# A change to a kernel

A Trainium2 kernel in raw Bass. Each change is traced through the code before it is run; then its result is given, and at the end why.

## The inputs

From the reference program:

~~~python
D_MODEL = 1024
BATCH = 1
SEQ = 1024
DEPTH = 2
GRID_W = 64
N_HEADS = 16
HEAD_DIM = D_MODEL // N_HEADS
NA_ROWS = 8
NA_COLS = 16
NA_QCOLS = NA_COLS
NA_KCOLS = 2 * NA_COLS
GQA_KV_HEADS = 4
GQA_GROUP = N_HEADS // GQA_KV_HEADS
Q_BLOCK = 128
ROPE_THETA = 10000.0
ROPE_PAIRS = HEAD_DIM // 4
N_GROUPS = 4
EXPERTS_PER_GROUP = 8
N_EXPERTS = N_GROUPS * EXPERTS_PER_GROUP
TOP_K = 2
D_EXPERT = D_MODEL // 2
MOE_BLOCK = 128
N_MIXERS = 2
N_NA_LAYERS = (DEPTH + 1) // 2
N_GQA_LAYERS = DEPTH // 2
DEEPNORM_ALPHA = (2 * DEPTH) ** 0.25
DEEPNORM_BETA = (8 * DEPTH) ** -0.25
ADA_INIT = 0.2
LN_EPS = 1e-5
RMS_EPS = 1e-6
DEPTH_2 = 1
CHUNK = 64
MLA_WIDTH = D_MODEL // 2
MLA_V_DIM = 64
MLA_HEADS = MLA_WIDTH // MLA_V_DIM
MLA_QK_NOPE = 64
MLA_QK_ROPE = 32
MLA_Q_RANK = D_MODEL // 4
MLA_KV_RANK = D_MODEL // 8
GDN_WIDTH = D_MODEL // 4
GDN_HEAD_DIM = 64
GDN_HEADS = GDN_WIDTH // GDN_HEAD_DIM
GDN_CONV = 4
POOL_WIDTH = D_MODEL - MLA_WIDTH - GDN_WIDTH
POOL_GROUPS = 4
def setup_inputs(seed=0):
    out = dict(first_inputs(seed))
    for name, value in second_inputs(seed + 1).items():
        if name != "x":
            out[name + "_2"] = value
    return out
def setup_inputs(seed=0):
    import zlib
    import numpy as np
    out = dict(_drawn_inputs(seed))
    spreads = {}
    factors = {'ada_b': 3.514,
     'na_rpb': 5.571,
     'gqa_q_norm': 8.0,
     'gqa_k_norm': 8.0,
     'moe_b_group': 5.332,
     'moe_b_expert': 4.68,
     'mla_q_norm_2': 8.0,
     'mla_kv_norm_2': 7.638,
     'gdn_a_log_2': 3.067,
     'gdn_out_norm_2': 19.689,
     'pool_scale_2': 10.57,
     'router_b_group_2': 28.07,
     'router_b_expert_2': 6.434}
    for name, (base, spread) in spreads.items():
        noise = np.random.default_rng([zlib.crc32(name.encode()), seed]).standard_normal(out[name].shape)
        drawn = base * np.exp(spread * noise) if base else spread * noise
        out[name] = __import__('jax').numpy.asarray(drawn.astype(out[name].dtype))
    for name, factor in factors.items():
        out[name] = (out[name] * factor).astype(out[name].dtype)
    return out
~~~

## The kernel

This version passes the check below. Parts that the changes do not touch are left out, as marked.

~~~python
import math
from contextlib import ExitStack
import numpy as np
import concourse.bass as bass
from concourse import mybir
P = 128
F32 = mybir.dt.float32
I32 = mybir.dt.int32
U32 = mybir.dt.uint32
ALU = mybir.AluOpType
ACT = mybir.ActivationFunctionType
AX = mybir.AxisListType
ds = bass.ds
S = 1024
D = 1024
TILES = S // P
GRID_W = 64
HEAD = 64
# ... lines 19 to 40 left out
    def sem(self, name):
        self.sems.append(self.nc.alloc_semaphore(f"{self.name}_{name}"))
        return self.sems[-1]
    def credit(self, pool, sems, source):
        spare = self.sb("spare", [1, 16])
        for sem in sems:
# ... lines 47 to 75 left out
def pair_attention(nc, name, qT, kT, v, oT, ident, ahead, *, heads, kv_heads):
    PAIRS, SHARE = heads // 2, heads // kv_heads
    UNITS, HALF = PAIRS * TILES, S // 2
    natural = oT.rearrange("p j (r g c) -> p j g r c", g=TILES, c=GRID_W // TILES)
    with Stage(nc, name) as st:
# ... lines 81 to 100 left out
        with st.block() as block:
# ... lines 102 to 107 left out
            def _(pe):
                def score(n):
                    j, t = n // TILES, n % TILES
                    for c in range(2):
                        for h in range(2):
                            half = slice(h * HEAD, (h + 1) * HEAD)
                            if c == 0 and n:
                                pe.wait_ge(p_ready, 2 * (n - 1) + h + 1)
                            last = pe.matmul(scores[h][:, c * HALF:(c + 1) * HALF], qT[half, j, t * P:(t + 1) * P],
                                             kT[half, 2 * j // SHARE, c * HALF:(c + 1) * HALF], start=True, stop=True)
# ... lines 118 to 156 left out
            def _(dve):
                def row_max(n):
                    dve.wait_ge(s_half, n + 1)
                    dve.tensor_reduce(parts[:, n % 2, 0:1], scores[0][:, 0:HALF], AX.X, ALU.max).then_inc(part_max, 1)
                    dve.wait_ge(s_ready, 2 * n + 1)
                    dve.tensor_reduce(parts[:, n % 2, 1:2], scores[0][:, HALF:], AX.X, ALU.max).then_inc(part_max, 1)
# ... lines 163 to 212 left out
def front(nc, name, a, w, mods, table, spread_table, keep, qT, kT, v, w_room):
    KC, CW, QW, RING, BANKS, LEAD = D // P, 512, 2048, 4, 4, 2
    QUARTERS = len(mods) * (6 * D // QW)
    STEPS, ITEMS = KC * (QUARTERS - 1), 48
    H, R, C = a["na_rpb"].shape[1:]
# ... lines 218 to 220 left out
    with Stage(nc, name) as st:
# ... lines 222 to 245 left out
        def quarter_of(q):
            weights, bias, which, dst = mods[q // 3]
            cols = slice(q % 3 * QW, (q % 3 + 1) * QW)
# ... lines 249 to 253 left out
        with st.block() as block:
# ... lines 255 to 310 left out
            def _(pe):
# ... lines 312 to 327 left out
                def by_channels(k, items):
                    pe.wait_ge(w0_in[k], 16)
                    pe.wait_ge(h_ready, k + 1)
                    for n in items:
# ... lines 332 to 378 left out
            def evacuate_item(eng, n, copy, scaled):
# ... lines 380 to 388 left out
                (scaled if c < 2 else copy)(dst, acc[n % BANKS][:, :]).then_inc(mm_cp[n % 2], 1)
# ... lines 390 to 403 left out
            def _(dve):
# ... lines 405 to 423 left out
                for k in range(KC):
                    pair = slice(2 * k, 2 * k + 2)
# ... lines 426 to 449 left out
def neighbour_pairs(nc, name, a, spread_table, qT, kT, v, flat, ident, raw, w_out, ahead, bias_room):
    H, PAIRS = 16, 8
    UNITS = PAIRS * TILES
    HALO = 3 * P
    with Stage(nc, name) as st:
# ... lines 455 to 480 left out
        with st.block() as block:
# ... lines 482 to 515 left out
            def _(pe):
                def score(n):
# ... lines 518 to 521 left out
                    for h in range(2):
                        half = slice(h * HEAD, (h + 1) * HEAD)
# ... lines 524 to 606 left out
            def _(act):
                copy = lambda o, i: act.activation(o, i, ACT.Copy)
                def exponentials(n):
                    cols = slice(0, keys(n)[1] * P)
# ... lines 611 to 630 left out
def last_norm(nc, name, x, given, alpha, x_out, pairs, gates, ident, x_room):
    HALF, DEEP = D // 2, 4
    with Stage(nc, name) as st:
# ... lines 634 to 642 left out
        scaled, y_done, z_done, summed, mean_done, warmed = (
            st.sem(n) for n in ("scaled", "y_done", "z_done", "summed", "mean_done", "warmed"))
        squared, eps_added, inv_done, root_done, centred, o_done = (
            st.sem(n) for n in ("squared", "eps_added", "inv_done", "root_done", "centred", "o_done"))
        with st.block() as block:
# ... lines 648 to 664 left out
            def _(pe):
                pe.wait_ge(scaled, 1)
                for t in range(TILES):
# ... lines 668 to 670 left out
                    for n in range(2):
                        for k, src in enumerate((first, second)):
                            last = pe.matmul(y[t % DEEP][:, n * HALF:(n + 1) * HALF], each[:, k, t], src[:, t, n * HALF:(n + 1) * HALF],
# ... lines 674 to 699 left out
            def _(dve):
# ... lines 701 to 715 left out
                def normed(t):
# ... lines 717 to 723 left out
                dve.tensor_tensor(each[:, :, :, :].rearrange("p k t q -> p (k t) q"), ident[:, :].unsqueeze(1).to_broadcast([P, 2 * TILES, P]),
                                  gates[:, :, :].rearrange("p k t -> p (k t)").unsqueeze(2).to_broadcast([P, 2 * TILES, P]), ALU.mult).then_inc(scaled, 1)
                for t in range(TILES + 2):
# ... lines 727 to 732 left out
                    if t >= 2:
                        normed(t - 2)
def norm_qkv(nc, name, x, given, alpha, x_out, pairs, gates, w, q_gain, k_gain, a, qT, kT, v, scale):
    KC, HALF, TURN, HQ, HK = D // P, D // 2, 2, 16, 4
    NH = HQ + HK
    W, QKW = w.shape[1], NH * HEAD
    GROUPS = W // 512
    FILLS = 5
    out_rows = x_out.rearrange("(r g c) n -> g r c n", g=TILES, c=GRID_W // TILES)
    with Stage(nc, name) as st:
        ident = a["kept_ident"]
        wt = st.sb("wt", [P, KC, W])
# ... lines 745 to 763 left out
        heads = lambda u: u.rearrange("p (h w) -> p h w", w=HEAD)
# ... lines 765 to 772 left out
        with st.block() as block:
# ... lines 774 to 841 left out
            def _(act):
# ... lines 843 to 854 left out
                def spread_qk(t):
                    cols = slice(t * P, (t + 1) * P)
# ... lines 857 to 923 left out
            def _(dve):
                step, shaped, turning = steps(dve, nv, 0), steps(dve, sd, 0), steps(dve, rv, 0)
                def combine(t):
# ... lines 927 to 931 left out
                    step(dve.bn_stats(bn[:, j, 0], z[:, j, 0:HALF]))
                    step(dve.bn_stats(bn[:, j, 1], z[:, j, HALF:]))
# ... lines 934 to 956 left out
                def rope(t):
                    u = qk[:, t % 2]
                    dve.wait_ge(squared, t + 1)
                    turning(dve.tensor_reduce(ms[:, :], heads(sq[:, :]), AX.X, ALU.add))
# ... lines 961 to 967 left out
                    for m, (h0, h1) in enumerate(parts):
                        last = dve.tensor_tensor(heads(u)[:, h0:h1], heads(u)[:, h0:h1], cos[:, m, t].unsqueeze(1).to_broadcast([P, h1 - h0, HEAD]), ALU.mult)
# ... lines 970 to 974 left out
                    dve.tensor_tensor(heads(out[:, 0:D]), heads(u)[:, 0:HQ], rn[:, 0:HQ].unsqueeze(2).to_broadcast([P, HQ, HEAD]), ALU.mult).then_inc(rope_done, 1)
                    for f in range(2):
                        last = dve.tensor_tensor(out[:, D:].rearrange("p (h f w) -> p h f w", f=2, w=HEAD)[:, :, f], heads(u)[:, HQ:],
                                                 rn[:, HQ:].unsqueeze(2).to_broadcast([P, HK, HEAD]), ALU.mult)
                    last.then_inc(rope_done, 1)
                def rope_last(m):
# ... lines 981 to 984 left out
                    last_step(dve.tensor_reduce(ms[:, h0:h1], heads(sq[:, h0 * HEAD:h1 * HEAD]), AX.X, ALU.add))
# ... lines 986 to 990 left out
                    last_step(dve.tensor_tensor(heads(u), heads(u), cos[:, m, LAST].unsqueeze(1).to_broadcast([P, h1 - h0, HEAD]), ALU.mult))
                    last_step(dve.tensor_tensor(u, u, turned_u, ALU.add))
                    dve.wait_ge(last_roots, m + 1)
                    if m == 0:
                        dve.wait_ge(turned, fills["qk", LAST - 1, 2] + 1)
                        dve.tensor_tensor(heads(out[:, 0:D]), heads(u), rn[:, 0:HQ].unsqueeze(2).to_broadcast([P, HQ, HEAD]), ALU.mult).then_inc(rope_done, 1)
                    else:
                        for f in range(2):
                            last = dve.tensor_tensor(out[:, D:].rearrange("p (h f w) -> p h f w", f=2, w=HEAD)[:, :, f], heads(u),
# ... lines 1000 to 1011 left out
def norm_mix(nc, name, x, given, alpha, x_out, pairs, gates, room, w, q_gain, kv_gain, w_uq, w_ukv, a, padded, qT, kT, v, scale, z_room):
    KC, HALF, TURN, MH, DK = D // P, D // 2, 2, 8, 96
    RQ, RKV, RR = 256, 128, 32
    LAT = RQ + RKV + RR
    W = w.shape[1]
    COLS = ((0, LAT), (LAT, LAT + 512), (LAT + 512, LAT + 1024), (LAT + 1024, W))
    GROUPS, UPS = len(COLS), 5
    proj = padded[GDN_TAPS - 1:, :]
    with Stage(nc, name) as st:
        ident = a["kept_ident"]
        wt = st.sb("wt", [P, KC, W])
# ... lines 1023 to 1031 left out
        pr, lat, latn, latT = st.sb("pr", [P, W - LAT]), spare.take([P, LAT]), st.sb("latn", [P, RQ + RKV + DK]), st.sb("latT", [P, 3, P])
# ... lines 1033 to 1053 left out
        with st.block() as block:
# ... lines 1055 to 1083 left out
            def _(pool):
                pool.memset(zero[:, :], 0.0).then_inc(zeroed, 1)
                pool.memset(latn[:, :], 0.0).then_inc(blank, 1)
                def spread_rope(t):
                    cols = slice(t * P, (t + 1) * P)
# ... lines 1089 to 1172 left out
            def _(act):
# ... lines 1174 to 1200 left out
                def spread_latents(t):
                    f = fills["lat", t, 0]
                    cols = slice(t * P, (t + 1) * P)
# ... lines 1204 to 1220 left out
                def keep_raised(t):
                    cols = slice(t * P, (t + 1) * P)
# ... lines 1223 to 1266 left out
            def _(dve):
                step, shaped, latent, turning = steps(dve, nv, 0), steps(dve, sd, 0), steps(dve, lv, 0), steps(dve, qv, 0)
                def combine(t):
# ... lines 1270 to 1274 left out
                    step(dve.bn_stats(bn[:, j, 0], z[:, j, 0:HALF]))
                    step(dve.bn_stats(bn[:, j, 1], z[:, j, HALF:]))
# ... lines 1277 to 1325 left out
def latent_attention(nc, name, qT, kT, v_dram, ident, ahead, *, heads, dk, taps, shifted, probs_room, held, keys):
    PAIRS = heads // 2
    UNITS = PAIRS * TILES
    TURN = 3
# ... lines 1330 to 1334 left out
    with Stage(nc, name) as st:
        v = st.sb("v", [P, TILES, heads * HEAD])
# ... lines 1337 to 1353 left out
        pre, mag, rel, lnp, gg, eb, beta, gc, kdf = (held["gates"][n] for n in GDN_GATES)
# ... lines 1355 to 1367 left out
        with st.block() as block:
# ... lines 1369 to 1452 left out
            def _(dve):
# ... lines 1454 to 1474 left out
                def gate_rates():
# ... lines 1476 to 1480 left out
                    setup(dve.reciprocal(beta[:, :, :], eb[:, :, :]))
# ... lines 1482 to 1484 left out
                def gate_decays():
                    dve.wait_ge(gate_p, 2)
                    setup(dve.tensor_tensor(flat(kdf), lasts, flat(gc), ALU.subtract))
# ... lines 1488 to 1554 left out
def out_norm(nc, name, weight_of, wr, given, x, alpha, x_out, h_out, keep, srcT, early, room, place=lambda k: k, x_room=None, z_room=None, x_tiles=TILES, side_room=None):
    KC, HALF, TURN = D // P, D // 2, 3
    R = wr.shape[2]
    gate, g, b, shift, scale = given
    with Stage(nc, name) as st:
# ... lines 1560 to 1571 left out
        SIDE = [slice(0, R), slice(P // 2, P // 2 + R)]
# ... lines 1573 to 1585 left out
        with st.block() as block:
# ... lines 1587 to 1609 left out
            def _(pe):
# ... lines 1611 to 1632 left out
                for t in range(TILES):
# ... lines 1634 to 1636 left out
                    for c, k in by_half if t == LAST else sorted(by_half, key=lambda v: v[1]):
                        last = pe.matmul(acc[t % 2][:, c * HALF:(c + 1) * HALF], srcT[:, place(k), t * P:(t + 1) * P],
                                         weight_of(k)[:, c * HALF:(c + 1) * HALF], start=k == 0, stop=k == KC - 1)
# ... lines 1640 to 1686 left out
            def _(dve):
# ... lines 1688 to 1700 left out
                def counted(t, c):
                    step(dve.bn_stats(bn[:, t % 2, c], z[:, t % 2, c * HALF:(c + 1) * HALF]))
                for t in range(TILES):
                    j = t % 2
                    if t == LAST:
                        if t in x_in:
                            dve.wait_ge(x_in[t], 16)
                        for c in range(2):
                            cols = slice(c * HALF, (c + 1) * HALF)
# ... lines 1710 to 1717 left out
                    else:
                        dve.wait_ge(mm_done, t + 1)
                        gated(t, slice(0, D))
# ... lines 1721 to 1723 left out
                        added(t, slice(0, D))
# ... lines 1725 to 1785 left out
        free, uses, before = [-1] * slots, [0] * slots, [None] * slots
# ... lines 1787 to 1797 left out
def mixture(nc, name, keep, bt, constants, h, wg, wu, wd, pairs, layer, row_table, gate_row, ahead, layout):
    F = wg.shape[-1]
    KC, FC = D // P, F // P
# ... lines 1801 to 1810 left out
    pins = slice(PINS[0], PINS[1] + 1, PINS[1] - PINS[0])
# ... lines 1812 to 1814 left out
    DEEP = 4 if layout.joint else 3
    ident, cst, raw, tok_id = (keep[n] for n in ("ident", "cst", "raw", "tok_id"))
    with Stage(nc, name) as st:
# ... lines 1818 to 1875 left out
        half = [slice(0, 4), slice(4, 8)]
# ... lines 1877 to 1886 left out
        def pieces(n):
            parts = layout.blocks[n][1]
            size = min(P if width == P else width & -width for _, _, width in parts)
            return [(r, slice(row + s, row + s + size)) for r, row, width in parts for s in range(0, width, size)]
# ... lines 1891 to 1899 left out
        def cols(e):
            return slice(e * 512, (e + 1) * 512)
        at = {}
        with st.block() as block:
# ... lines 1904 to 2185 left out
            def _(pe):
# ... lines 2187 to 2199 left out
                def list_pins():
                    for i in range(PINNED):
                        pe.wait_ge(d, at[f"pin{i}"])
                    for t in range(T):
                        for i in range(PINNED):
                            part = slice(i * HALF_P, (i + 1) * HALF_P)
# ... lines 2206 to 2399 left out
GDN_H = 4
GDN_W = GDN_H * HEAD
GDN_TAPS = 4
GDN_GATES = ("pre", "mag", "rel", "lnp", "gg", "eb", "beta", "gc", "kdf")
GDN_HELD = {"early": [11776], "z": [TILES, GDN_W], "square": [6, P], "small": [8, 64], "ab": [TILES, 2 * GDN_H], "al": [GDN_H], "dtb": [GDN_H], "og": [64]}
def gdn_loads(held, padded, first, first_ab, first_z, conv_w, a_log, dt_bias, out_gain, a):
    W, H = GDN_W, GDN_H
    early = held["early"]
    loads = [(held["ab"][:, :, :], rows(padded[GDN_TAPS - 1:, first_ab:first_ab + 2 * H])), (held["al"][:, :], a_log.partition_broadcast(P)),
             (held["dtb"][:, :], dt_bias.partition_broadcast(P)), (held["square"][:, :, :], a["gdn_square"]), (held["small"][:, :, :], a["gdn_small"]),
             (held["og"][:, :], out_gain.partition_broadcast(P)), (held["z"][:, :, :], rows(padded[GDN_TAPS - 1:, first_z:first_z + W]))]
    for s in range(GDN_TAPS):
        loads.append((early[:, 6144 + s * 3 * W:6144 + (s + 1) * 3 * W], conv_w[s].partition_broadcast(P)))
        for t in range(2):
            at = (t * GDN_TAPS + s) * 3 * W
            loads.append((early[:, at:at + 3 * W], padded[t * P + s:(t + 1) * P + s, first:first + 3 * W]))
# ... lines 2416 to 2420 left out
def gdn_views(held, flat):
    W = GDN_W
    early = held["early"]
    xt = early[:, 0:2 * GDN_TAPS * 3 * W].rearrange("p (j s n) -> p j s n", j=2, s=GDN_TAPS)
    cw = early[:, 6144:6144 + GDN_TAPS * 3 * W].rearrange("p (s n) -> p s n", s=GDN_TAPS)
    acc = early[:, 9216:9216 + 6 * W].rearrange("p (j n) -> p j n", j=2)
    homes = [flat[:, t * 3 * W:(t + 1) * 3 * W] for t in range(5)] + [acc[:, 0], acc[:, 1], xt[:, 1, 0]]
    return xt, cw, homes
def gdn(nc, name, padded, first, a, mixT, room, flat_room, held, past_keys, keys, dec, pooled, w_pool, ahead, kq_room):
    H, W = GDN_H, GDN_W
    G, STEPS = len(POOL_WINDOWS), TILES // 2
    HALF = TILES // 2
    LEVELS = 6
    N = 2 * TILES
    C = 64
    with Stage(nc, name) as st:
# ... lines 2437 to 2439 left out
        sq = early[:, 10752:10752 + 4 * W].rearrange("p (j n) -> p j n", j=2)
        UW = early[:, 0:4096].rearrange("p (n w) -> p n w", w=2 * C)
        MT = early[:, 4096:6144].rearrange("p (n w) -> p n w", w=C)
        QT = early[:, 6144:8192].rearrange("p (n w) -> p n w", w=C)
        states = early[:, 8192:10240].rearrange("p (n h w) -> p n h w", n=N, h=2)
        mid = past_keys[:, 0:6, :].rearrange("p h s -> p (h s)")
        qkv = mid[:, :].rearrange("p (t n) -> p t n", t=TILES)
        X, XT, tt = (mid[:, n * 2048:(n + 1) * 2048].rearrange("p (n w) -> p n w", w=C) for n in range(3))
        osq = mid[:, 0:2048].rearrange("p (t n) -> p t n", t=TILES)
        KQT = keys[:, 0:4096].rearrange("p (n w) -> p n w", w=2 * C)
        kT = keys[:, 4096:6144].rearrange("p (n w) -> p n w", w=P)
        e = [keys[:, n * 2048:(n + 1) * 2048].rearrange("p (n w) -> p n w", w=C) for n in range(2)]
        glI = keys[:, 4096:6144].rearrange("p (n h w) -> p n h w", n=N, h=2)
        kb = sb("kb", [P, TILES, W])
        res = kb
        qd = sb("qd", [P, TILES, W])
        VR, KQ = Room(flat_room).take([P, TILES * H, 2 * C]), kq_room.rearrange("p (n w) -> p n w", w=2 * C)
        dec, at = dec.rearrange("p (n w) -> p n w", w=C), past_keys[:, 6:8, :].rearrange("p h (n w) -> p (h n) w", w=C)
        diag = at
        CUM, LAST, SAME, MINUS, LAST0 = range(5)
        past = past_keys[:, :, :].rearrange("p h s -> p (h s)")
        pp = past[:, 2048:4096].rearrange("p (t n) -> p t n", t=TILES)
        band = past[:, 4096:5632].rearrange("p (d g s) -> p d g s", d=3, g=G)
        pw = past[:, 5632:5632 + G // 2 * C].rearrange("p (a n) -> p a n", n=C)
        psc = past[:, 5760:5760 + G // 2]
        pdT = past[:, 6144:7168].rearrange("p (j n) -> p j n", j=2)
        ident = a["kept_ident"]
        ident2, upper, masks = small[:, 0], small[:, 1], small[:, 2:]
        beta, gc, kdf = (held["gates"][n] for n in ("beta", "gc", "kdf"))
        eg, nbe = (sb(n, [P, TILES, H]) for n in ("eg", "nbe"))
        glx = early[:, 6144:6144 + 2 * TILES * H].rearrange("p (c n) -> p c n", c=2)
        spot = lambda n, size: room[:, :, :].rearrange("p t n -> p (t n)")[:, n * TILES * H:(n + size) * TILES * H].rearrange("p (t h) -> p t h", t=TILES)
        ms, inv, rn = (spot(2 * n, 2) for n in range(3))
        ms2, inv2, rn2 = (spot(n, 1) for n in range(6, 9))
        ps = st.ps("ps", [P, 8, 512])
# ... lines 2475 to 2480 stand in the diff
            pair(n) for n in ("e_ready", "t_done", "tt_ready", "x_done", "xt_done", "x_ready", "xt_ready"))
        uw_done, uw_v, uw_a, mq_done, mt_ready, qt_ready = (pair(n) for n in ("uw_done", "uw_v", "uw_a", "mq_done", "mt_ready", "qt_ready"))
        s_done, s_ready = pair("s_done"), pair("s_ready")
        kq_slot, mq_slot, b_done, within_done, qs_slot, inner_ready, o_ready = (
            st.sem(n) for n in ("kq_slot", "mq_slot", "b_done", "within_done", "qs_slot", "inner_ready", "o_ready"))
        res_turned = [st.sem(f"res_turned{f}") for f in range(2)]
        pool_in, ahead_in, pd_done, pd_cp, pm_done, pm_scaled = (
            st.sem(n) for n in ("pool_in", "ahead_in", "pd_done", "pd_cp", "pm_done", "pm_scaled"))
        o_done, o_sq, o_sum, o_inv, o_rn, o_scaled, out_ready = (
            st.sem(n) for n in ("o_done", "o_sq", "o_sum", "o_inv", "o_rn", "o_scaled", "out_ready"))
        flat = lambda v: v.rearrange("p t h -> p (t h)")
        wide = lambda v, n=C: v.unsqueeze(2).to_broadcast([P, v.shape[1], n])
        each = lambda v, n: v.unsqueeze(1).to_broadcast([P, n, C])
        heads = lambda v: v.rearrange("p t (h w) -> p t h w", w=C)
        per_head = lambda v, f: v[:, HALF * f:HALF * (f + 1)].unsqueeze(3).to_broadcast([P, HALF, H, C])
        items = lambda f: slice(16 * f, 16 * f + 16)
        by_head = lambda v: v.rearrange("p (t h) w -> p t h w", h=H)
        half = lambda c: slice(c * C, (c + 1) * C)
        def banks(b, n, w):
            return ps[:, b:b + n].rearrange("p b s -> p (b s)").rearrange("p (n w) -> p n w", w=w)
        T_BANK, X_BANK = (0, 2), (4, 6)
        TURN_BANK = {"k": ((0, 3), (6, 7)), "q": ((2, 5), (0, 3)), "kb": ((1, 4), (2, 1))}
        KQ_BANK = (4, 0)
        out_tiles = (0, 1, 4, 5), (2, 3, 6, 7)
        mix_part = lambda f, g: mixT[:, 2 * f + 1].rearrange("p (b a n) -> p b a n", b=2, a=2)[:, :, g]
        turned_bank = lambda f, g: 4 + g + 2 * f
        with st.block() as block:
            @block.sync
            def _(sp):
                after_uw, after_mt, after_mq = ahead
                sp.wait_ge(uw_done[1], 1)
# ... lines 2512 to 2522 left out
                sp.wait_ge(z_ready, 2)
                for dst, src in after_mq:
                    sp.dma_start(dst, src).then_inc(ahead_in, 16)
                sp.wait_ge(ahead_in, 16 * (len(after_uw) + len(after_mt) + len(after_mq)))
            @block.vector
            def _(dve):
                setup = steps(dve, su_v, 0)
                def negative_keys():
                    dve.wait_ge(su_a, 3)
                    setup(dve.scalar_tensor_tensor(nbe[:, :, :], eg[:, :, :], -1.0, beta[:, :, :], ALU.mult, ALU.mult))
                def last_decay(c):
                    dve.wait_ge(su_a, 3)
                    for hp in range(2):
                        part = glx[half(hp), c].rearrange("p (t g h) -> p t g h", t=TILES, g=2)[:, :, :, hp]
                        for g in range(2):
                            dve.tensor_tensor(glI[half(hp), c:N:2, g], small[half(hp), 0].unsqueeze(1).to_broadcast([C, TILES, C]),
                                              part[:, :, g].unsqueeze(2).to_broadcast([C, TILES, C]), ALU.mult).then_inc(gl_ready, 1)
                def sums(t):
                    if t:
                        dve.wait_ge(squared, t)
                    dve.tensor_reduce(ms[:, t], sq[:, t % 2].rearrange("p (h w) -> p h w", w=C), AX.X, ALU.add).then_inc(summed, 1)
                def normalise(f):
                    t = slice(HALF * f, HALF * f + HALF)
                    dve.wait_ge(summed, HALF * (f + 1))
                    dve.tensor_scalar(ms[:, t], ms[:, t], RMS_EPS, None, ALU.add).then_inc(inv_ready, 1)
                    dve.wait_ge(inv_ready, 2 * f + 1)
                    dve.reciprocal(inv[:, t], ms[:, t]).then_inc(inv_ready, 1)
                def norm_keys(f):
                    t = slice(HALF * f, HALF * f + HALF)
                    v = heads(qkv[:, t, 0:2 * W])
                    dve.wait_ge(rn_ready, 2 * f + 2)
# ... lines 2554 to 2571 stand in the diff
                        dve.wait_ge(dec_ready, 4)
                    dve.wait_ge(atqk_done, f + 1)
                    dve.tensor_tensor(at[:, it], banks(KQ_BANK[f], 4, P)[:, :, 0:C], dec[:, it], ALU.mult).then_inc(at_ready, 1)
                    dve.tensor_tensor(KQ[:, it, C:2 * C], banks(KQ_BANK[f], 4, P)[:, :, C:2 * C], dec[:, it], ALU.mult).then_inc(qk_ready, 1)
                def level_input(lv, f):
                    it = items(f)
                    dve.tensor_tensor(e[lv % 2][:, it], at[:, it], each(masks[:, lv], 16), ALU.mult).then_inc(e_ready[f], 1)
                for t in range(TILES):
                    sums(t)
                    if t % HALF == HALF - 1:
# ... lines 2582 to 2592 stand in the diff
                    level_input(0, f)
                for lv in range(LEVELS):
                    for f in range(2):
# ... lines 2596 to 2601 stand in the diff
                        else:
                            if lv < LEVELS - 1:
                                dve.wait_ge(x_done[f], lv)
                                dve.tensor_tensor(X[:, it], X[:, it], banks(X_BANK[f], 2, C), ALU.subtract).then_inc(x_ready[f], 1)
                            dve.wait_ge(xt_done[f], lv)
                            dve.tensor_tensor(XT[:, it], XT[:, it], banks(T_BANK[f], 2, C), ALU.subtract).then_inc(xt_ready[f], 1)
                        if lv + 1 < LEVELS:
                            level_input(lv + 1, f)
                    if 1 <= lv <= 2:
                        last_decay(lv - 1)
                for f in range(2):
                    dve.wait_ge(uw_done[f], 1)
                    for b in range(2):
                        n = 4 * f + b
                        dve.tensor_copy(UW[:, 4 * n:4 * n + 4].rearrange("p n w -> p (n w)"), ps[:, n]).then_inc(uw_v[f], 1)
                dve.wait_ge(gl_ready, 8)
                for f in range(2):
                    dve.wait_ge(mq_done[f], 1)
                    for m in range(2):
                        if m:
                            dve.wait_ge(qt_ready[f], 1)
                        b = 4 * f + 2 * m
                        dve.tensor_tensor(MT[:, 4 * b:4 * b + 8], banks(b, 2, P)[:, :, 0:C],
                                          glI[:, 2 * b:2 * b + 4].rearrange("p n h w -> p (n h) w"), ALU.add).then_inc(mt_ready[f], 1)
                for n in range(N - 1):
                    dve.wait_ge(s_done[0], n + 1)
                    dve.tensor_copy(states[:, n + 1, 0], ps[:, n % 2, 0:C]).then_inc(s_ready[0], 1)
                for g in range(2):
                    o = ps[:, 4 + g:8:2].rearrange("p b (n w) -> p b n w", w=C)
                    group = lambda v: v.rearrange("p (b a t) h -> p b a (t h)", b=2, a=2)[:, :, g]
                    wide_group = lambda v: v.rearrange("p (b a t) (h w) -> p b a (t h) w", b=2, a=2, w=C)[:, :, g]
                    dve.wait_ge(o_done, g + 1)
# ... lines 2634 to 2657 left out
            def _(act):
                setup = steps(act, su_a, 0)
                def spread_decays():
                    setup(act.activation(eg[:, :, :], gc[:, :, :], ACT.Exp))
                    setup(act.activation(kdf[:, :, :], kdf[:, :, :], ACT.Exp))
                    act.wait_ge(su_p, 1)
                    setup(act.activation(glx[:, :, :], ps[:, 2, 0:2 * TILES * H].rearrange("p (c n) -> p c n", c=2), ACT.Exp))
                def decays():
                    for b in range(4):
                        act.wait_ge(su_p, 2 + b)
                        act.activation(dec[:, 8 * b:8 * b + 8], banks(4 + b, 1, C), ACT.Exp).then_inc(dec_ready, 1)
                def roots(f):
                    t = slice(HALF * f, HALF * f + HALF)
                    act.wait_ge(inv_ready, 2 * f + 2)
                    act.activation(rn[:, t, 0:H], inv[:, t, 0:H], ACT.Sqrt, scale=1.0 / C).then_inc(rn_ready, 1)
                    act.activation(rn[:, t, H:2 * H], inv[:, t, H:2 * H], ACT.Sqrt).then_inc(rn_ready, 1)
                def copy_turns(f):
                    fills = [(kind, m) for kind in ("k", "q", "kb") for m in range(2)]
                    for i, (kind, m) in enumerate(fills):
                        k0, bank = 8 * f + 4 * m, TURN_BANK[kind][f][m]
                        act.wait_ge(turned, 6 * f + i + 1)
                        if kind == "k":
                            act.activation(kT[:, k0:k0 + 4].rearrange("p n w -> p (n w)"), ps[:, bank], ACT.Copy).then_inc(turns_copied, 1)
                        else:
                            part = slice(C, 2 * C) if kind == "q" else slice(0, C)
                            act.activation(KQT[:, 2 * k0:2 * k0 + 8, part], banks(bank, 1, C), ACT.Copy).then_inc(turns_copied, 1)
                def silu(t):
                    act.activation(qkv[:, t], homes[t], ACT.Silu).then_inc(silu_done, 1)
                    act.wait_ge(silu_done, t)
                    if t >= 2:
                        act.wait_ge(summed, t - 1)
                    act.activation(sq[:, t % 2], qkv[:, t, 0:2 * W], ACT.Square).then_inc(squared, 1)
                for t in range(1, TILES):
                    silu(t)
                roots(0)
                roots(1)
                spread_decays()
                decays()
                copy_turns(0)
                copy_turns(1)
                act.activation(z[:, :, :], z[:, :, :], ACT.Silu).then_inc(z_ready, 1)
                act.wait_ge(z_ready, 1)
                for lv in range(1, LEVELS):
                    for f in range(2):
                        act.wait_ge(t_done[f], lv + 1)
                        act.activation(tt[:, items(f)], banks(T_BANK[f], 2, C), ACT.Copy).then_inc(tt_ready[f], 1)
                for f in range(2):
                    act.wait_ge(uw_done[f], 1)
                    for b in range(2, 4):
                        n = 4 * f + b
                        act.activation(UW[:, 4 * n:4 * n + 4].rearrange("p n w -> p (n w)"), ps[:, n], ACT.Copy).then_inc(uw_a[f], 1)
                for f in range(2):
                    act.wait_ge(mq_done[f], 1)
                    for m in (1, 0):
                        if m == 0:
                            act.wait_ge(mt_ready[f], 1)
                        b = 4 * f + 2 * m
                        act.activation(QT[:, 4 * b:4 * b + 8], banks(b, 2, P)[:, :, C:2 * C], ACT.Copy).then_inc(qt_ready[f], 1)
                for n in range(N - 1):
                    act.wait_ge(s_done[1], n + 1)
                    act.activation(states[:, n + 1, 1], ps[:, 2 + n % 2, 0:C], ACT.Copy).then_inc(s_ready[1], 1)
                    if n % 4 == 3 or n == N - 2:
                        b = n // 4
                        act.wait_ge(within_done, 8 * (b + 1))
                        act.activation(res[:, 2 * b:2 * b + 2].rearrange("p t n -> p (t n)"), ps[:, 4 + b], ACT.Copy).then_inc(inner_ready, 1)
                def out_squares(g):
                    act.wait_ge(o_ready, 3 + 2 * g)
                    parts = lambda v: v.rearrange("p (b a t) n -> p b a (t n)", b=2, a=2)[:, :, g]
                    act.activation(parts(osq), parts(res), ACT.Square).then_inc(o_sq, 1)
                def out_roots(g):
                    group = lambda v: v.rearrange("p (b a t) h -> p b a (t h)", b=2, a=2)[:, :, g]
                    act.wait_ge(o_sum, 3 * g + 3)
                    act.activation(group(rn2), group(inv2), ACT.Sqrt).then_inc(o_rn, 1)
                def copy_means(u):
                    act.wait_ge(pd_done, u + 1)
                    if u >= 2:
                        act.wait_ge(pm_done, u - 1)
                    act.activation(pdT[:, u % 2], ps[:, u % 2], ACT.Copy).then_inc(pd_cp, 1)
                def scale_pooled(u):
                    act.wait_ge(pm_done, u + 1)
                    for j in range(G // 2):
                        last = act.activation(mixT[:, 5 + 2 * j, 2 * u * P:(2 * u + 2) * P], ps[:, 2 + u % 2, 2 * P * j:2 * P * (j + 1)],
                                              ACT.Copy, scale=psc[:, j:j + 1])
                    last.then_inc(pm_scaled, 1)
                out_squares(0)
                act.wait_ge(pool_in, 16 * 5)
                copy_means(0)
                copy_means(1)
                out_roots(0)
                scale_pooled(0)
                copy_means(2)
                scale_pooled(1)
                out_squares(1)
                copy_means(3)
                out_roots(1)
                scale_pooled(2)
                scale_pooled(3)
                for g in range(2):
                    act.wait_ge(res_turned[1], g + 1)
# ... lines 2757 to 2762 stand in the diff
                                   each(og[:, :], TILES * H), ALU.mult).then_inc(z_ready, 1)
            @block.tensor
            def _(pe):
                for c in range(2):
                    last = pe.matmul(ps[:, 2, c * TILES * H:(c + 1) * TILES * H], square[:, LAST0 + c], flat(gc[:, :, :]), start=True, stop=True)
                last.then_inc(su_p, 1)
                for b in range(4):
                    it = slice(8 * b, 8 * b + 8)
                    pe.matmul(ps[:, 4 + b], square[:, SAME], diag[:, it].rearrange("p n w -> p (n w)"), start=True, stop=False)
                    pe.matmul(ps[:, 4 + b], square[:, MINUS], wide(flat(gc[:, :, :])[:, it]), start=False, stop=False)
                    pe.matmul(ps[:, 4 + b], ident[:, :], each(upper, 8), start=False, stop=True).then_inc(su_p, 1)
                def turn(f):
                    pe.wait_ge(normed, f + 1)
                    if f:
                        pe.wait_ge(dec_ready, 4)
                    else:
                        pe.wait_ge(su_a, 3)
                    for kind, src in (("k", qkv[:, :, W:2 * W]), ("q", qkv[:, :, 0:W]), ("kb", kb[:, :, :])):
                        if kind == "q" and f == 0:
                            pe.wait_ge(dec_ready, 2)
                        if kind == "kb":
                            pe.wait_ge(kb_ready, f + 1)
                        for m in range(2):
                            if f and kind != "k":
                                pe.wait_ge(turns_copied, {"q": 1, "kb": 3}[kind] + (2 * m if kind == "kb" else m))
                            for i in range(4):
                                t, g = HALF * f + 2 * m + i // 2, i % 2
                                last = pe.transpose(ps[:, TURN_BANK[kind][f][m], i * P:(i + 1) * P], src[:, t, g * P:(g + 1) * P], ident[:, :])
                            last.then_inc(turned, 1)
                def scores(f):
                    pe.wait_ge(turns_copied, 12 if f else 8)
                    for slot in range(4):
                        if slot >= 2:
                            pe.wait_ge(kq_slot, 4 * f + slot - 1)
                        for g in range(2):
                            for c in range(2):
                                for hp in range(2):
                                    b = (slot + 2 * hp) % 4
                                    n = (HALF * f + b) * 2 + g
                                    h = 2 * g + hp
                                    last = pe.matmul(ps[half(c), KQ_BANK[f] + b, h * P:(h + 1) * P], kT[half(hp), n, half(c)], KQT[half(hp), 2 * n + c],
                                                     start=True, stop=True)
                        last.then_inc(kq_slot, 1)
                    pe.wait_ge(kq_slot, 4 * f + 4)
                    pe.sem_inc(atqk_done, 1)
                def product(f, base, left, right):
                    for i in range(16):
                        for c in range(2):
                            n = 16 * f + i
                            last = pe.matmul(ps[half(c), base + i // 8, i % 8 * C:(i % 8 + 1) * C], left[half(c), n],
                                             right[half(c)] if right is ident2 else right[half(c), n], start=True, stop=True)
                    return last
                turn(0)
                turn(1)
                scores(0)
                scores(1)
                pe.wait_ge(at_ready, 2)
                pe.wait_ge(qk_ready, 2)
                for lv in range(LEVELS):
                    for f in range(2):
                        pe.wait_ge(e_ready[f], lv + 1)
                        if lv:
                            pe.wait_ge(x_ready[f], lv)
                            pe.wait_ge(xt_ready[f], lv)
                        product(f, T_BANK[f], e[lv % 2], X if lv else ident2).then_inc(t_done[f], 1)
                    for f in range(2):
                        if lv:
                            pe.wait_ge(tt_ready[f], lv)
                            if lv < LEVELS - 1:
                                product(f, X_BANK[f], XT, tt).then_inc(x_done[f], 1)
# ... lines 2833 to 2839 stand in the diff
                            for c in range(2):
                                n = 16 * f + 4 * b + h
                                last = pe.matmul(ps[half(c), 4 * f + b, h * P:(h + 1) * P], XT[half(c), n], VR[half(c), n], start=True, stop=True)
                    last.then_inc(uw_done[f], 1)
                for f in range(2):
                    pe.wait_ge(uw_v[f], 2)
                    pe.wait_ge(uw_a[f], 2)
                    for slot in range(4):
                        if slot >= 2:
                            pe.wait_ge(mq_slot, 4 * f + slot - 1)
                        for g in range(2):
                            tiles = [(c, hp, HALF * f + (slot + 2 * c) % 4, 2 * g + hp) for hp in range(2) for c in range(2)]
                            for c, hp, t, h in tiles:
                                col = (2 * c + g) * P
                                pe.matmul(ps[half(hp), t, col:col + P], UW[half(c), 4 * t + h, C:2 * C], KQ[half(c), 4 * t + h], start=True, stop=False)
                            for c, hp, t, h in tiles:
                                col = (2 * c + g) * P
                                last = pe.matmul(ps[half(hp), t, col + C:col + P], qd[half(c), t, h * C:(h + 1) * C], ident2[half(c)],
                                                 start=False, stop=True)
                        last.then_inc(mq_slot, 1)
                    pe.wait_ge(mq_slot, 4 * f + 4)
                    pe.sem_inc(mq_done[f], 1)
                def written(n):
                    t, c = n // 2, n % 2
                    for g in range(2):
                        for hp in range(2):
                            h = 2 * g + hp
                            last = pe.matmul(ps[half(hp), 2 * g + n % 2, 0:C], KQ[half(c), 4 * t + h, 0:C], UW[half(c), 4 * t + h, 0:C],
                                             start=True, stop=n == 0)
                    last.then_inc(b_done, 1)
                inside = [(b, t2, h) for b in range(4) for t2 in range(2) for h in range(H)]
                def within(k):
                    b, t2, h = inside[k]
                    for c in range(2):
                        n = 4 * (2 * b + t2) + h
                        last = pe.matmul(ps[half(c), 4 + b, (4 * t2 + h) * C:(4 * t2 + h + 1) * C], KQ[half(c), n, C:2 * C], UW[half(c), n, 0:C],
# ... lines 2876 to 3037 left out
def stages(nc, a, out, keep):
# ... lines 3039 to 3081 left out
    with nc.sbuf_tensor("v1", [P, TILES, KVH * HEAD], F32) as v1:
        norm_qkv(nc, "n1", x1, behind, alpha, x2, shared["pairs"], keep["gates"], a["gqa_w_qkv"][0],
                 a["gqa_q_norm"][0], a["gqa_k_norm"][0], a, q1T, k1T, v1, HEAD ** -0.5)
        with nc.sbuf_tensor("o1T", [P, D // P, S], F32) as o1T:
            with nc.sbuf_tensor("w1", [P, D // P, D], F32) as w1:
                given, wr = norm_rows(lasting, R)
                pair_attention(nc, "gqa", q1T, k1T, v1, o1T, keep["ident"],
                               [(w1[:, :, :], a["gqa_w_o"][0].rearrange("(c p) n -> p c n", p=P))] +
                               norm_loads(given, wr, mod1, 2, a["ln_g"][1, 0], a["ln_b"][1, 0], mod1, 3, a["w_router"][1]), heads=16, kv_heads=KVH)
# ... lines 3091 to 3094 left out
    RQ, RKV, RR, MH, NOPE = 256, 128, 32, 8, 64
    AT_GDN = RQ + RKV + RR
# ... lines 3097 to 3104 left out
    with nc.sbuf_tensor("mixT", [P, D // P, S], F32) as mixT:
        k2 = spread[:, 0:8192].rearrange("p (h s) -> p h s", h=MH)
        if True:
# ... lines 3108 to 3110 left out
            with ExitStack() as around:
                past_values = Room(keep["flat"][:, 4096:])
                held = {n: past_values.take([P] + GDN_HELD[n]) for n in ("square", "small", "ab", "og")}
                held.update({n: around.enter_context(nc.sbuf_tensor(f"gdn_{n}", [P] + shape, F32)) for n, shape in GDN_HELD.items() if n not in held})
                held["gates"] = {n: around.enter_context(nc.sbuf_tensor(f"gdn_{n}", [P, TILES, GDN_H], F32)) for n in GDN_GATES}
                held["ea"] = around.enter_context(nc.sbuf_tensor("gdn_ea", [P, GDN_H], F32))
                latent_attention(nc, "mla", mixT, k2T, v2, keep["ident"],
                                 gdn_loads(held, padded, AT_GDN, AT_AB, AT_Z, a["gdn_conv_2"][0], a["gdn_a_log_2"][0], a["gdn_dt_bias_2"][0], a["gdn_out_norm_2"][0], a),
                                 heads=MH, dk=NOPE + RR, taps=gdn_views(held, keep["flat"]), shifted=(padded, AT_GDN), probs_room=top, held=held, keys=k2)
                keys, dec = (around.enter_context(nc.sbuf_tensor(f"gdn_{n}", [P, size], F32)) for n, size in (("keys", 6144), ("dec", 2048)))
# ... lines 3121 to 3131 left out
def kernel(**inputs):
# ... lines 3133 to 3147 left out
    for name, value in {**inputs, **host_constants()}.items():
# ... lines 3149 to 3155 left out
~~~

## The check

Each version is built for the chip and then run in the instruction-level simulator with its race detector on. The run must end, and the outputs must be finite and agree with the reference within bounds. A version can fail by a data race, a semaphore race, a deadlock, NaN or inf, wrong values, a read of memory that it has not written, or a refusal by the build. The simulator fills memory that was never written with NaN and refuses most reads of bytes that still belong to an earlier tile.

## Change 1, to the kernel above

~~~diff
--- before.py
+++ after.py
@@ -2475,6 +2475,7 @@
         su_v, su_a, su_p, dec_ready, gl_ready, z_ready = (st.sem(n) for n in ("su_v", "su_a", "su_p", "dec_ready", "gl_ready", "z_ready"))
         silu_done, squared, summed = (st.sem(n) for n in ("silu_done", "squared", "summed"))
         inv_ready, rn_ready, normed, kb_ready, scaled = (st.sem(n) for n in ("inv_ready", "rn_ready", "normed", "kb_ready", "scaled"))
+        spread_scaled = st.sem("spread_scaled")
         turned, turns_copied, atqk_done, at_ready, qk_ready = (st.sem(n) for n in ("turned", "turns_copied", "atqk_done", "at_ready", "qk_ready"))
         pair = lambda n: [st.sem(f"{n}{f}") for f in range(2)]
         e_ready, t_done, tt_ready, x_done, xt_done, x_ready, xt_ready = (
@@ -2554,18 +2555,12 @@
                     dve.tensor_tensor(v, v, rn[:, t].unsqueeze(3).to_broadcast([P, HALF, 2 * H, C]), ALU.mult).then_inc(normed, 1)
                     dve.wait_ge(normed, f + 1)
                     dve.tensor_tensor(heads(kb[:, t]), heads(qkv[:, t, W:2 * W]), per_head(beta, f), ALU.mult).then_inc(kb_ready, 1)
-                def scale_values(f):
-                    t, it = slice(HALF * f, HALF * f + HALF), items(f)
+                def scale_last_values():
+                    t, it = slice(HALF, TILES), items(1)
                     k_, v_ = (heads(qkv[:, t, n * W:(n + 1) * W]) for n in range(1, 3))
-                    dve.tensor_tensor(by_head(VR[:, it, 0:C]), v_, per_head(beta, f), ALU.mult).then_inc(scaled, 1)
-                    if f == 0:
-                        negative_keys()
-                    dve.tensor_tensor(by_head(VR[:, it, C:2 * C]), k_, per_head(nbe, f), ALU.mult).then_inc(scaled, 1)
-                def scale_rest(f):
-                    t, it = slice(HALF * f, HALF * f + HALF), items(f)
-                    q_, k_ = (heads(qkv[:, t, n * W:(n + 1) * W]) for n in range(2))
-                    dve.tensor_tensor(heads(qd[:, t]), q_, per_head(eg, f), ALU.mult).then_inc(scaled, 1)
-                    dve.tensor_tensor(by_head(KQ[:, it, 0:C]), k_, per_head(kdf, f), ALU.mult).then_inc(scaled, 1)
+                    dve.tensor_tensor(by_head(VR[:, it, 0:C]), v_, per_head(beta, 1), ALU.mult).then_inc(scaled, 1)
+                    dve.wait_ge(su_v, 1)
+                    dve.tensor_tensor(by_head(VR[:, it, C:2 * C]), k_, per_head(nbe, 1), ALU.mult).then_inc(scaled, 1)
                 def decayed(f):
                     it = items(f)
                     if f == 0:
@@ -2582,11 +2577,9 @@
                         normalise(t // HALF)
                 norm_keys(0)
                 norm_keys(1)
-                scale_values(0)
-                scale_rest(0)
-                scale_values(1)
+                negative_keys()
+                scale_last_values()
                 decayed(0)
-                scale_rest(1)
                 decayed(1)
                 dve.wait_ge(at_ready, 2)
                 for f in range(2):
@@ -2596,6 +2589,7 @@
                         it = items(f)
                         if lv == 0:
                             dve.wait_ge(e_ready[f], 1)
+                            dve.wait_ge(spread_scaled, 4 + 2 * f)
                             dve.tensor_tensor(XT[:, it], each(ident2, 16), e[0][:, it], ALU.subtract).then_inc(xt_ready[f], 1)
                             dve.wait_ge(t_done[f], 1)
                             dve.tensor_tensor(X[:, it], each(ident2, 16), banks(T_BANK[f], 2, C), ALU.subtract).then_inc(x_ready[f], 1)
@@ -2757,6 +2751,25 @@
                     act.activation(mix_part(1, g), ps[:, turned_bank(1, g)].rearrange("p (b n) -> p b n", b=2), ACT.Copy)
             @block.gpsimd
             def _(pool):
+                def scale_first_values():
+                    t, it = slice(0, HALF), items(0)
+                    pool.tensor_tensor(by_head(VR[:, it, 0:C]), heads(qkv[:, t, 2 * W:3 * W]), per_head(beta, 0), ALU.mult).then_inc(spread_scaled, 1)
+                def scale_first_keys():
+                    t, it = slice(0, HALF), items(0)
+                    pool.wait_ge(su_v, 1)
+                    pool.tensor_tensor(by_head(VR[:, it, C:2 * C]), heads(qkv[:, t, W:2 * W]), per_head(nbe, 0), ALU.mult).then_inc(spread_scaled, 1)
+                def scale_rest(f):
+                    t, it = slice(HALF * f, HALF * f + HALF), items(f)
+                    q_, k_ = (heads(qkv[:, t, n * W:(n + 1) * W]) for n in range(2))
+                    pool.tensor_tensor(heads(qd[:, t]), q_, per_head(eg, f), ALU.mult).then_inc(spread_scaled, 1)
+                    pool.tensor_tensor(by_head(KQ[:, it, 0:C]), k_, per_head(kdf, f), ALU.mult).then_inc(spread_scaled, 1)
+                pool.wait_ge(normed, 1)
+                scale_first_values()
+                pool.wait_ge(su_a, 3)
+                scale_rest(0)
+                scale_first_keys()
+                pool.wait_ge(normed, 2)
+                scale_rest(1)
                 pool.wait_ge(z_ready, 1)
                 pool.wait_ge(uw_done[0], 1)
                 pool.tensor_tensor(heads(z[:, :, :]).rearrange("p t h w -> p (t h) w"), z[:, :, :].rearrange("p t (h w) -> p (t h) w", w=C),
@@ -2833,7 +2846,8 @@
                             product(f, T_BANK[f], tt, XT).then_inc(xt_done[f], 1)
                 for f in range(2):
                     pe.wait_ge(xt_ready[f], LEVELS)
-                pe.wait_ge(scaled, 8)
+                pe.wait_ge(scaled, 2)
+                pe.wait_ge(spread_scaled, 6)
                 for f in range(2):
                     for b in range(4):
                         for h in range(H):
~~~

### Trace

1. Hunks in order.
 - New semaphore `spread_scaled`.
 - The vector helpers `scale_values(f)` and `scale_rest(f)` go. `scale_last_values()` writes `VR[:, 16:32]` and increments `scaled` twice, with `dve.wait_ge(su_v, 1)` between.
 - Vector call order becomes `negative_keys()`, `scale_last_values()`, `decayed(0)`, `decayed(1)`.
 - At `lv == 0` the vector queue gains `wait_ge(spread_scaled, 4 + 2 * f)`, which is 4 and then 6, before writing `XT`.
 - GpSimd gains six `tensor_tensor` instructions: `VR` first half, `qd` both halves, `KQ[..., 0:C]` both halves.
 - The tensor queue waits `scaled >= 2` and `spread_scaled >= 6` in place of `scaled >= 8`.

2. Counts. `scaled` had 2+2+2+2 = 8 increments and now has 2. `spread_scaled` gets: first values 1, rest(0) 2 and 3, first keys 4, rest(1) 5 and 6. Both tensor waits equal the totals. The only vector waits are 4 and 6.

3. Operand legality. GpSimd cannot access PSUM, by the Trainium skill's PSUM page. The operands are `VR` (`Room(flat_room)`), `qkv` (a view of `past_keys`), `beta`, `nbe`, `eg`, `kdf`, `qd` and `KQ` (from `kq_room`). All are SBUF views; `ps` is not among them. The shapes are the ones the vector engine used: `by_head(VR[:, 0:16, 0:C])` is [P, 4, 4, 64], and `per_head(beta, 0)` broadcasts [P, 4, 4] to [P, 4, 4, 64]. GpSimd already runs a `tensor_tensor` multiply with a broadcast `each(og...)`.

4. Order of the GpSimd inputs. Are `qkv` v columns complete at `normed >= 1`? `normed` 1 comes from `norm_keys(0)`, after `rn_ready >= 2`. `rn_ready` 1 and 2 come from ScalarE `roots(0)`, behind `inv_ready >= 2`, behind `summed >= 4`, and `sums(t)` waits `squared >= t`, with t up to 3. `squared` t follows `silu_done >= t` on ScalarE, so tiles 1 to 3 of `qkv` are complete. Tile 0 is not written here by `silu`, since the loop starts at 1; it is made before this stage, as `sums(0)` reads `sq` with no wait. First values are closed for q, k and v columns alike.

5. Second half. `normed >= 2` needs `norm_keys(1)`, behind `rn_ready >= 4`, `summed >= 8` and `squared >= 7`. Could `normed` reach 2 without `norm_keys(0)`'s increment? Each call increments once and waits `f + 1` before proceeding, so the values are in order.

6. `eg`, `kdf`. `su_a` counts ScalarE setup steps: `eg` 1, `kdf` 2, `glx` 3. GpSimd waits `su_a >= 3`, after which all have landed. `beta` and `gc` are held from the earlier stage. `nbe` is written by `negative_keys` with `setup(...)`, whose `steps(dve, su_v, 0)` increments `su_v`. Its body is left out, but the vector code elsewhere relies on the step incrementing its semaphore. Is su_v 1 from `negative_keys`? It is the only printed `setup` on the vector queue before that point, and no other user is printed there. GpSimd waits `su_v >= 1` before first keys, and the vector queue waits it before its own `nbe` read. The ordering is closed.

7. Deadlock. Does `negative_keys` before `decayed` make a cycle? It waits `su_a >= 3`, needing ScalarE `spread_decays`, which needs `su_p >= 1` and `roots(1)`, which needs `inv_ready >= 4` from the vector queue's earlier `normalise(1)`. `su_p` 1 is the tensor queue's first group. All lie before. The old code ran `negative_keys` after the same calls. GpSimd needs `normed` and `su_a` and `su_v`, none of which depends on GpSimd. Vector `lv == 0` waits `spread_scaled >= 4`, then 6 for f = 1; GpSimd never waits on anything after `su_v` until `z_ready`. No cycle. `z_ready` >= 1 comes after, and its GpSimd increment to 2 is merely later on that queue; the vector wait precedes nothing GpSimd needs.

8. Overwrites: what reuses the memory GpSimd reads? `X`, `XT` and `tt` are thirds of `mid` = `past_keys[:, 0:6]`, 6144 floats, and `qkv` is all of `mid` at 768 per tile. `X` spans 0:2048, `XT` 2048:4096, `tt` 4096:6144. Per half (16 items × 64 = 1024): `XT` f=0 is 2048:3072, f=1 is 3072:4096. `X` f=0 is 0:1024, f=1 is 1024:2048. `qkv` tiles 0 to 3 cover 0:3072, tiles 4 to 7 cover 3072:6144.

9. `XT` f=0 (2048:3072) lies within tiles 2 and 3, read by first-half GpSimd instructions. The wait is 4: first values, rest(0) and first keys, all first-half readers. `X` f=0 at 0:1024 and f=1 at 1024:2048 are tiles 0 to 2, first half. `XT` f=1 at 3072:4096 is tiles 4 and 5, read by rest(1), whose increments are 5 and 6; the wait is 6. Does `spread_scaled >= 4` imply the first four are complete, or could a second-half instruction fill the count? GPSIMD is strict FIFO, as the skill states, and an instruction completes only when all eight cores are done. Cores may run ahead individually, though completion joins on the slowest core, and a later instruction's join cannot precede an earlier one's when each core runs in order. The increments are thus in order on one queue.

10. `tt` at 4096:6144 is tiles 5 to 7. ScalarE writes `tt` at lv 1 after `t_done[f] >= 2`. `t_done[0]` 2 requires the tensor queue past `e_ready[0] >= 2`, `x_ready[0] >= 1`, `xt_ready[0] >= 1`, and in program order past level 0's f=1 product. `tt[:, items(0)]` is 4096:5120, tiles 5 and 6, read by rest(1). Does `t_done[0] = 2` imply `spread_scaled >= 6`? The level 1 product for f=0 needs `e_ready[0] >= 2`, which vector `level_input(1, 0)` increments at the end of trip (0, 0), before trip (0, 1) waits for 6. The tensor queue then runs `product` for f=0 at lv 1: `x_ready[0] >= 1`, `xt_ready[0] >= 1` hold after trip (0, 0). So `t_done[0]` can reach 2 with only `spread_scaled >= 4` observed. In the unlikely timing, ScalarE's copy to `tt` 4096:5120 meets rest(1) reads of `qkv` tiles 5 and 6.

11. Is another order present? rest(1) reads q columns 0:256 and k columns 256:512 of each tile. Tile 5 begins at 3840: q,k 3840:4352 overlaps 4096:4352. Tile 6 begins at 4608: 4608:5120 lies inside. So the bytes do overlap. Other waits on the path: does the tensor queue wait GpSimd at level 0? Before the levels it waits `at_ready >= 2` and `qk_ready >= 2`, both from vector `decayed`. Vector `dve.wait_ge(at_ready, 2)` likewise. ScalarE before the levels waits `turned`, no GpSimd. Old code ran `scale_rest(1)` on the vector queue before `decayed(1)`, so `at_ready` 2 covered it; the change drops this cover for `tt`.

12. Does level 1's `tt` order come from the tensor queue's second f? At level 0, `if lv:` skips products. At lv 1 the f loop runs f=0 first, giving `t_done[0]` = 2 before f=1 waits `xt_ready[1] >= 1`, which carries the 6. ScalarE takes f=0 at once. So the `tt[:, items(0)]` write has only `spread_scaled >= 4` behind it. For f=1, `tt` 5120:6144 follows `t_done[1] >= 2`, behind `xt_ready[1]`, hence 6.

13. `KQ`: vector `decayed` writes `KQ[..., C:2C]`, GpSimd 0:C, disjoint columns. Readers on the tensor queue come after `spread_scaled >= 6`. `glx`: `last_decay` only reads it. Level inputs `e` sit in `keys`, `at` in `past_keys[:, 6:8]`, disjoint from `qkv`.

14. Weighing. Values, counts and legality hold. The ScalarE copy into `tt[:, 0:16]` at level 1 and GpSimd `scale_rest(1)` reading `qkv` tiles 5 and 6 have no ordering edge, and a race detector that goes by ordering edges reports it, whatever the timing. The forecast is a data race.

Verdict before the run: it fails with a data race (chance of passing: 14 in 100).

### Result

The version failed with a data race.

~~~text
RaceCondition: Single-core race (core 0)
WRITE(keep_ahead) without proper synchronization with prior op READ(keep_ahead) which is Pool instruction #434, but this WRITE is only synchronized with Pool instructions through #432.
Prior Instruction I-24958 :  PL TensorTensor out=[dt.float32@keep_ahead_set+10240:[[12288, 128], [128, 16], [1, 64]]] in=[dt.float32@keep_ahead_set+3328:[[12288, 128], [768, 4], [1, 256]], dt.float32@gdn_kdf_set+16:[[32, 128], [1, 16], [0, 64]]] op=AluOpType.mult  update:S[gdn_spread_scaled]++1
Current Instruction I-24841 : ACT Activation wait:S[gdn_t_done0]>=2 out=[dt.float32@keep_ahead_set+4096:[[12288, 128], [1, 1024]]] in=[dt.float32@gdn_ps_set:[[4096, 128], [1, 1024]], 0, 1, 0] func=ActivationFunctionType.Copy  update:S[gdn_tt_ready0]++1
~~~

## Trying a fix

Step 10 found this: READ #434 is `scale_rest(1)` reading `qkv` k columns, the WRITE is ScalarE's `tt` copy after `t_done[0] >= 2`, and #432 is the fourth `spread_scaled` increment. ScalarE must see six; waiting there leaves the vector queue's count of 4 intact.

~~~diff
--- before.py
+++ after.py
@@ -2692,4 +2692,5 @@
                 act.activation(z[:, :, :], z[:, :, :], ACT.Silu).then_inc(z_ready, 1)
                 act.wait_ge(z_ready, 1)
+                act.wait_ge(spread_scaled, 6)
                 for lv in range(1, LEVELS):
                     for f in range(2):
~~~

Six is the total of `spread_scaled`, so every GpSimd read of `qkv` is complete before any `tt` write. The six instructions need only `normed`, `su_a` and `su_v`, all produced before ScalarE reaches this wait, so no cycle arises. The `X` and `XT` writes already have counts 4 and 6. The remaining risk is a conflict through a left-out line or a room whose other uses are not printed. Chance of passing: 88 in 100.

The patched version passed the check.

The patched version passed, so the race is gone and no other showed in the simulator; it was not run on a chip. The wait cures the fault: the first `tt` copy now waits for both `scale_rest(1)` instructions, and gives up any overlap with them. Raising the vector queue's first count to 6 would also serve, but hold back `XT`. The forecast's "all produced before ScalarE reaches this wait" is false for `su_v`: nothing ScalarE awaited orders `negative_keys()`. That step itself waits only for `su_a`, and the `norm_keys(1)` before it on the vector queue is behind the `turned` counts that ScalarE has already awaited, so no cycle follows.

## Why change 1 failed

The rule that decides the case is that a write must be ordered, by a wait or a barrier, after another engine's earlier read of the same bytes; it is in the code and the message. Before the change, `scale_rest(1)` ran on the vector queue ahead of `decayed(1)`, so the tensor queue's `at_ready` wait of 2 covered these reads.

The Trainium skill's overview says engines run in parallel unless a semaphore stands between them, so a chip is exposed: a late GpSimd read would scale overwritten keys. Whether its timing does so was not run.

The trace in hindsight. The forecast of a data race was right, and by the true cause, found in steps 10 to 12. The named reader is the k-column instruction. The q columns of tile 6 (4608:4864), read by the instruction before it, overlap too; the patched version's count of 6 covers both.

Step 7 is false in "GpSimd never waits on anything after `su_v` until `z_ready`": `pool.wait_ge(normed, 2)` stands between. It closes, since `norm_keys(1)` precedes the vector waits on `spread_scaled`. Step 7's "the vector wait precedes nothing GpSimd needs" is false too: the waits gate `XT`, on which `uw_done[0]` depends, and GpSimd has `pool.wait_ge(uw_done[0], 1)`. That wait stands after all six increments, so there is still no cycle.

Step 6 rests on the left-out body of `steps`; step 3 takes `kq_room` and `flat_room` as SBUF although their origin is left out. No second fault showed.

To carry over. When reads move to another engine, list every later writer of the bytes read, on every engine and under every alias, and follow each writer's wait back to the count that its first trip really carries; a wait placed in a later trip of the loop does not cover it.
